# A change to a kernel

A Trainium2 kernel in raw Bass. Each change is traced through the code before it is run; then its result is given, and at the end why.

## The inputs

From the reference program:

~~~python
D_MODEL = 1024
BATCH = 1
SEQ = 256
DEPTH = 2
ATTN_HEADS = 8
HEAD_DIM = 64
ATTN_WIDTH = ATTN_HEADS * HEAD_DIM
LRU_BLOCKS = 8
LRU_BLOCK_W = 64
LRU_WIDTH = LRU_BLOCKS * LRU_BLOCK_W
MIX_WIDTH = ATTN_WIDTH + LRU_WIDTH
IN_COLS = 3 * ATTN_WIDTH + 2 * LRU_WIDTH
DILATED_PAIRS = ((128, 1), (512, 4), (2048, 16))
Q_BLOCK = 128
ROT_DIM = HEAD_DIM // 4
ROPE_THETA = 500000.0
ATTN_SCALE = 1.0 / math.sqrt(HEAD_DIM)
NEG_INF = -1e30
CONV_W = 4
LRU_C = 8.0
D_FF = 3584
N_EXPERTS = 8
TOP_K = 2
N_DENSE = (DEPTH + 1) // 2
N_MOE = DEPTH // 2
RMS_EPS = 1e-6
kernel_name = "hymba_dilated_rglru_moe_trunk"
_drawn_inputs = setup_inputs
def setup_inputs(seed: int = 0) -> dict:
    key = jax.random.key(seed)
    ks = jax.random.split(key, 26)
    f32 = jnp.float32
    def nrm(k, shape, fan_in):
        return jax.random.normal(k, shape, f32) * (fan_in ** -0.5)
    def gain(k, shape):
        return 1.0 + 0.02 * jax.random.normal(k, shape, f32)
    x = jax.random.normal(ks[0], (BATCH, SEQ, D_MODEL), f32)
    offset = jax.random.randint(ks[1], (BATCH, 1), 0, 4096, dtype=jnp.int32)
    positions = (offset + jnp.arange(SEQ, dtype=jnp.int32)[None, :]).astype(jnp.int32)
    u = jax.random.uniform(ks[2], (DEPTH, LRU_WIDTH), f32, 0.9, 0.999)
    a0 = u ** (1.0 / LRU_C)
    lru_lambda = jnp.log(a0) - jnp.log1p(-a0)
    return {
        "x": x,
        "positions": positions,
        "pre_mix_g": gain(ks[3], (DEPTH, D_MODEL)),
        "w_in": nrm(ks[4], (DEPTH, D_MODEL, IN_COLS), D_MODEL),
        "conv_w": nrm(ks[5], (DEPTH, CONV_W, LRU_WIDTH), CONV_W),
        "conv_b": 0.02 * jax.random.normal(ks[6], (DEPTH, LRU_WIDTH), f32),
        "w_rgate": nrm(ks[7], (DEPTH, LRU_BLOCKS, LRU_BLOCK_W, LRU_BLOCK_W), LRU_BLOCK_W),
        "b_rgate": 0.02 * jax.random.normal(ks[8], (DEPTH, LRU_WIDTH), f32),
        "w_igate": nrm(ks[9], (DEPTH, LRU_BLOCKS, LRU_BLOCK_W, LRU_BLOCK_W), LRU_BLOCK_W),
        "b_igate": 0.02 * jax.random.normal(ks[10], (DEPTH, LRU_WIDTH), f32),
        "lru_lambda": lru_lambda,
        "attn_out_g": gain(ks[11], (DEPTH, ATTN_WIDTH)),
        "lru_out_g": gain(ks[12], (DEPTH, LRU_WIDTH)),
        "w_out": nrm(ks[13], (DEPTH, MIX_WIDTH, D_MODEL), MIX_WIDTH),
        "post_mix_g": gain(ks[14], (DEPTH, D_MODEL)),
        "pre_ffn_g": gain(ks[15], (DEPTH, D_MODEL)),
        "post_ffn_g": gain(ks[16], (DEPTH, D_MODEL)),
        "dense_w_gate": nrm(ks[17], (N_DENSE, D_MODEL, D_FF), D_MODEL),
        "dense_w_up": nrm(ks[18], (N_DENSE, D_MODEL, D_FF), D_MODEL),
        "dense_w_down": nrm(ks[19], (N_DENSE, D_FF, D_MODEL), D_FF),
        "router_w": nrm(ks[20], (N_MOE, D_MODEL, N_EXPERTS), D_MODEL),
        "moe_w_gate": nrm(ks[21], (N_MOE, N_EXPERTS, D_MODEL, D_FF), D_MODEL),
        "moe_w_up": nrm(ks[22], (N_MOE, N_EXPERTS, D_MODEL, D_FF), D_MODEL),
        "moe_w_down": nrm(ks[23], (N_MOE, N_EXPERTS, D_FF, D_MODEL), D_FF),
    }
def setup_inputs(seed=0):
    import zlib
    import numpy as np
    out = dict(_drawn_inputs(seed))
    spreads = {}
    factors = {'b_rgate': 8.0, 'b_igate': 8.0}
    for name, (base, spread) in spreads.items():
        noise = np.random.default_rng([zlib.crc32(name.encode()), seed]).standard_normal(out[name].shape)
        drawn = base * np.exp(spread * noise) if base else spread * noise
        out[name] = __import__('jax').numpy.asarray(drawn.astype(out[name].dtype))
    for name, factor in factors.items():
        out[name] = (out[name] * factor).astype(out[name].dtype)
    return out
~~~

## The kernel

This version passes the check below. Parts that the changes do not touch are left out, as marked.

~~~python
from contextlib import ExitStack
import math
import numpy as np
import concourse.bass as bass
from concourse import mybir
F32 = mybir.dt.float32
F32R = mybir.dt.float32r
I32 = mybir.dt.int32
ALU = mybir.AluOpType
ACT = mybir.ActivationFunctionType
AX_X = mybir.AxisListType.X
P = 128
T = 256
TT = T // P
D = 1024
DK = D // P
LAYERS = 2
HEADS, DH = 8, 64
AW = HEADS * DH
LW = 512
LJ = LW // P
# ... lines 22 to 24 left out
FF = 3584
EXPERTS = 8
# ... lines 27 to 32 left out
AHEAD = 6
FC = UCOLS // DK
NCH = FF // FC
FPC = FC // P
EC = 512
ENC = FF // EC
ETC = EC // P
C = 128
NCHUNK = -(-T // C)
NCAND = (NCHUNK - 1) * EXPERTS
NEXTRA = (2 * T - 1) // C
NITEM = EXPERTS + NEXTRA
# ... lines 45 to 70 left out
PARAM_COLS = [("conv_w", LAYERS * LJ * TAPS),
              ("conv_b", LAYERS * LJ), ("b_rgate", LAYERS * LJ), ("b_igate", LAYERS * LJ),
# ... lines 73 to 79 stand in the diff
        out[name] = (at, at + n)
        at += n
    return out, at
PAR, NPAR = columns(PARAM_COLS)
CON, NCON = columns(CONST_COLS)
def constants():
    c = np.zeros((P, NCON), np.float32)
    p = np.arange(P)[:, None]
    def put(name, v):
        a, b = CON[name]
        c[:, a:b] = v
# ... lines 91 to 96 left out
    put("mask", np.where(count > 0, np.log(np.maximum(count, 1)) / SCALE, NEG))
# ... lines 98 to 103 stand in the diff
def stat(layer, which, tt):
    return (layer * 5 + which) * TT + tt
def build(nc, x, positions, consts, params, gains, gate_blocks, in_units, out_units,
          dense_gate, dense_up, dense_down, moe_gate, moe_up, moe_down, out):
    with ExitStack() as ctx:
        def sb(name, shape, dt=F32):
            return ctx.enter_context(nc.sbuf_tensor(name, shape, dt))
        def sem(name):
            return ctx.enter_context(nc.semaphore(name))
# ... lines 113 to 117 left out
        hT_hi = sb("hT_hi", [P, DK, T], F32R)
        hT_lo = sb("hT_lo", [P, DK, T], F32R)
        gain = sb("gain", [P, 3, D])
        qk = sb("qk", [P, TT, 2 * AW])
        y_sum = sb("y_sum", [P, TT, D])
        u_pad = sb("u_pad", [P, LJ, T + TAPS - 1])
        lru_y = sb("lru_y", [P, LJ, T])
# ... lines 125 to 127 left out
        lru_g = sb("lru_g", [P, LJ, T])
        act_hi = sb("act_hi", [P, 4, T], F32R)
        act_lo = sb("act_lo", [P, 4, T], F32R)
        blocks = sb("blocks", [P, 2, LJ, P])
        con = sb("con", [P, NCON])
        par = sb("par", [P, NPAR])
        rw_hi = sb("rw_hi", [P, DK, EXPERTS], F32R)
        rw_lo = sb("rw_lo", [P, DK, EXPERTS], F32R)
        ones = sb("ones", [P, P])
# ... lines 137 to 148 left out
        lg = sb("lg", [P, 6, TT, EXPERTS])
        top = sb("top", [P, 6, TT])
        gates = sb("gates", [P, TT, EXPERTS])
# ... lines 152 to 158 stand in the diff
        extra_i = sb("extra_i", [P, 1 + NEXTRA], I32)
        def flat(t):
            return t[:, :, :].rearrange("p a b -> p (a b)")
        v_at = hn[:, :, 0:AW]
        o_at = hn[:, :, AW:2 * AW]
        rot = flat(lru_g)[:, 0:4 * 2 * HEADS * HALF].rearrange("p (a h d) -> p a h d", a=4, d=HALF)
        masked = flat(lru_d)[:, 0:6 * P].rearrange("p (a c) -> p a c", a=2)
# ... lines 166 to 171 stand in the diff
        pick = flat(lru_g)[:, 0:TT * C].rearrange("p (t c) -> p t c", t=TT)
        pick_g = flat(lru_g)[:, TT * C:2 * TT * C].rearrange("p (t c) -> p t c", t=TT)
        pick_gT = flat(lru_g)[:, 2 * TT * C:2 * TT * C + T]
        q_hi, k_hi = act_hi, act_lo
        q_lo, k_lo = hT_lo[:, 0:LJ, :], hT_hi[:, 0:LJ, :]
        psum = ctx.enter_context(nc.psum_tensor("psum", [P, 8, 512], F32))
        ps = [psum[:, i, :] for i in range(8)]
        NORM_BANKS = (0, 1, 6, 7)
        def cc(name, a=None, b=None):
            lo, hi = CON[name]
            return con[:, lo + (a or 0):(lo + b) if b is not None else hi]
# ... lines 183 to 185 left out
        ident = cc("ident")
# ... lines 187 to 190 left out
        pre_gain_loaded = sem("pre_gain_loaded")
# ... lines 192 to 196 left out
        half_done = sem("half_done")
# ... lines 198 to 212 left out
        gelu_ready = sem("gelu_ready")
        gates_mm = sem("gates_mm")
        sigmoids = sem("sigmoids")
# ... lines 216 to 222 left out
        mixR_f32 = sem("mixR_f32")
        mixR_hi = sem("mixR_hi")
        mixR_ready = sem("mixR_ready")
        qk_evac = sem("qk_evac")
        v_evac = sem("v_evac")
        rot_ready = sem("rot_ready")
        qk_tr = sem("qk_tr")
        qkT_hi_ready = sem("qkT_hi_ready")
        qkT_ready = sem("qkT_ready")
# ... lines 232 to 235 left out
        probsT_ready = sem("probsT_ready")
# ... lines 237 to 245 left out
        prod_ready = sem("prod_ready")
# ... lines 247 to 252 stand in the diff
        mask_ready = sem("mask_ready")
        slots_mm = sem("slots_mm")
        routed = sem("routed")
        pick_ready = sem("pick_ready")
# ... lines 257 to 260 left out
        tok_hi_ready = sem("tok_hi_ready")
        tok_ready = sem("tok_ready")
# ... lines 263 to 269 left out
        @block.sync
# ... lines 271 to 276 stand in the diff
            for n, (kind, layer, i) in enumerate(PRE):
# ... lines 278 to 322 left out
        def _(pe):
            def product(dst, stationary, moving, start, stop):
                s_hi, s_lo = stationary
                m_hi, m_lo = moving
                pe.matmul(dst, s_hi, m_hi, start=start, stop=False)
                pe.matmul(dst, s_hi, m_lo, start=False, stop=False)
                return pe.matmul(dst, s_lo, m_hi, start=False, stop=stop)
# ... lines 330 to 333 left out
            def hT(k, a=0, b=T):
                return hT_hi[:, k, a:b], hT_lo[:, k, a:b]
# ... lines 336 to 349 left out
            def channels(n, bank, layer=None):
                for s in range(2):
# ... lines 352 to 354 left out
                    for j in range(2):
                        w = cols(half_at(2 * n + s), j * P, P, FC)
                        for k in range(4):
# ... lines 358 to 365 stand in the diff
                        for k in range(4):
                            mm = product(ps[bank + tt][:, at * FC:(at + 1) * FC],
                                         hT(4 * s + k, tt * P, (tt + 1) * P), w(k),
                                         start=(s == 0 and k == 0), stop=(s == 1 and k == 3))
                    mm.then_inc(half_done, 1)
# ... lines 371 to 381 left out
            def mixer(layer):
# ... lines 383 to 389 left out
                for h in range(2):
# ... lines 391 to 422 stand in the diff
                        pe.wait_ge(masked_ready, HEADS * layer + h - 1)
                    lo = (h % 2) * DH
# ... lines 425 to 429 left out
                    product(ps[h % 2][:, P:3 * P], q(P, T), k(0, T), start=True, stop=True).then_inc(scores_ready, 1)
                def turn(h):
                    pe.wait_ge(probs_ready, HEADS * layer + h + 1)
# ... lines 433 to 442 stand in the diff
                    pe.matmul(ps[7][:, d], pT[:, P:2 * P], v_at[:, 0, d], start=True, stop=False)
                    pe.matmul(ps[7][:, d], pT[:, 2 * P:3 * P], v_at[:, 1, d],
# ... lines 445 to 476 left out
            def dense():
                norm_transposes(0, PRE_FFN)
                for n, (kind, c) in enumerate(DENSE_UNITS):
# ... lines 480 to 490 left out
                    for s in range(2):
# ... lines 492 to 509 left out
                        mm.then_inc(half_done, 1)
            mixer(0)
            dense()
# ... lines 513 to 529 stand in the diff
                    for k in range(4):
                        for tt in range(TT):
                            mm = pe.matmul(ps[b][:, k * C:(k + 1) * C],
                                           hn[:, tt, (4 * b + k) * P:(4 * b + k + 1) * P], pick[:, tt, :],
                                           start=(tt == 0), stop=(tt == TT - 1))
                    mm.then_inc(gathered, 1)
# ... lines 536 to 539 left out
            with pe.Fori(0, extras + EXPERTS) as item:
                def turn_prod(c):
                    pe.wait_ge(prod_ready, item * ENC + (NCH + c + 1))
# ... lines 543 to 558 stand in the diff
                        h = 2 * (NPRE + n) + s
                        pe.wait_ge(lo_ready, item * (2 * NEU) + (h + 1))
# ... lines 561 to 573 left out
                        mm.then_inc(half_done, 1)
                    if (kind, c, i) == ("down", 0, 1):
                        pe.wait_ge(pick_g_ready, item + 1)
# ... lines 577 to 582 stand in the diff
                for o, bank in enumerate((2, 3, 6, 7)):
                    tt, half = o // 2, o % 2
                    pe.matmul(ps[bank], pick_gT[:, tt * P:(tt + 1) * P],
# ... lines 586 to 592 stand in the diff
                    act.wait_ge(cleared, 2)
# ... lines 594 to 604 left out
            def split_hi(h, item=None):
# ... lines 606 to 611 left out
                if h >= AHEAD:
# ... lines 613 to 620 stand in the diff
                if r >= 1:
# ... lines 622 to 632 left out
            def tokens_of(tt):
                return psum[:, 2 + 2 * tt:4 + 2 * tt, :].rearrange("p a b -> p (a b)")
# ... lines 635 to 640 stand in the diff
            def small_functions():
# ... lines 642 to 650 left out
            def mixer(layer):
# ... lines 652 to 663 left out
                for i in range(2):
                    act.wait_ge(half_done, 2 * (first + i + 3))
                    act.activation(lru_g[:, 2 * i:2 * i + 2, :], psum[:, 4 + 2 * i:6 + 2 * i, 0:T],
                                   ACT.Gelu_apprx_tanh).then_inc(gelu_ready, 1)
                    keep_up(first + i + 3)
# ... lines 669 to 675 stand in the diff
                act.wait_ge(sigmoids, LJ * (layer + 1))
# ... lines 677 to 685 left out
                act.activation(lru_a[:, :, :], lru_a[:, :, :], ACT.Sqrt).then_inc(sqrt_ready, 1)
# ... lines 687 to 704 stand in the diff
                        ins = act.activation(probs[:, h % 2, c], masked[:, h % 2, c], ACT.Exp, scale=SCALE,
                                             bias=negmax[:, h % 2, 2 + tt:3 + tt], accum_out=den[:, h, tt:tt + 1])
                    ins.then_inc(probs_ready, 1)
# ... lines 708 to 713 stand in the diff
                    for k in (2 * b, 2 * b + 1):
                        ins = act.activation(hT_hi[:, k, :], ps[b][:, (k % 2) * T:(k % 2 + 1) * T], ACT.Identity,
# ... lines 716 to 751 left out
            def tok_hi(first):
                for b in range(2):
                    act.wait_ge(gathered, first + (b + 1))
                    act.activation(hT_hi[:, 4 * b:4 * b + 4, 0:C], ps[b].rearrange("p (k c) -> p k c", k=4),
                                   ACT.Copy).then_inc(tok_hi_ready, 1)
# ... lines 757 to 759 left out
            with act.Fori(0, extras + EXPERTS) as item:
# ... lines 761 to 764 left out
                for n, (kind, c, i) in enumerate(EXPERT_UNITS):
                    if kind == "up" and i == 1:
                        act.wait_ge(half_done, item * (2 * NEU) + 2 * (NPRE + n + 1))
# ... lines 768 to 776 stand in the diff
                    if (kind, c, i) == ("down", ENC - 1, 1):
                        act.wait_ge(half_done, item * (2 * NEU) + 2 * (NPRE + NEU))
# ... lines 779 to 784 stand in the diff
        @block.vector
        def _(dve):
            links = [0]
            def link(ins):
                links[0] += 1
                ins.then_inc(dve_chain, 1)
                dve.wait_ge(dve_chain, links[0])
# ... lines 792 to 798 left out
            def keep_up(units, halves=AHEAD):
                while split_next[0] < 2 * units + halves:
                    split_lo(split_next[0])
                    split_next[0] += 1
            def minus(dst, value, hi):
                return dve.tensor_tensor(dst, value, hi.bitcast(F32), ALU.subtract)
# ... lines 805 to 808 left out
            def angles():
                dve.wait_ge(pos_loaded, 16)
                dve.wait_ge(consts_loaded, 16)
                link(dve.tensor_copy(top[:, 0, :], pos_i[:, :]))
                for tt in range(TT):
                    link(dve.tensor_scalar(small[:, 0, tt, :], cc("inv_freq"), top[:, 0, tt:tt + 1], None, ALU.mult))
                magic = 12582912.0
                link(dve.tensor_scalar(small[:, 1, :, :], small[:, 0, :, :], 1.0 / (2 * math.pi), None, ALU.mult))
                link(dve.tensor_scalar(small[:, 1, :, :], small[:, 1, :, :], magic, None, ALU.add))
                link(dve.tensor_scalar(small[:, 1, :, :], small[:, 1, :, :], magic, None, ALU.subtract))
                c1 = 6.28125
                c2 = 0.0019350051879882812
                c3 = 2 * math.pi - c1 - c2
                for c in (c1, c2, c3):
                    link(dve.scalar_tensor_tensor(out=small[:, 0, :, :], in0=small[:, 1, :, :], scalar=-c,
                                                  in1=small[:, 0, :, :], op0=ALU.mult, op1=ALU.add))
                lim = 3.1415925
                link(dve.tensor_scalar(small[:, 2, :, :], small[:, 0, :, :], -lim, lim, ALU.max, ALU.min))
                link(dve.tensor_scalar(small[:, 0, :, :], small[:, 0, :, :], math.pi / 2, None, ALU.add))
                link(dve.tensor_scalar(small[:, 1, :, :], small[:, 0, :, :], math.pi, -2 * math.pi, ALU.is_gt, ALU.mult))
                link(dve.tensor_tensor(small[:, 0, :, :], small[:, 0, :, :], small[:, 1, :, :], ALU.add))
                dve.tensor_scalar(small[:, 3, :, :], small[:, 0, :, :], -lim, lim, ALU.max,
                                  ALU.min).then_inc(angles_ready, 1)
# ... lines 832 to 837 left out
            def softplus_start():
                dve.wait_ge(params_loaded, 16)
                dve.scalar_tensor_tensor(out=sp[:, 0, :], in0=lam, scalar=-1.0, in1=lam, op0=ALU.mult,
                                         op1=ALU.max).then_inc(explam_ready, 1)
# ... lines 842 to 858 left out
            def normalise(layer, which):
                n = 2 * layer + (which == PRE_FFN)
                dve.wait_ge(pre_gain_loaded, 16 * (n + 1))
                for tt in range(TT):
                    r = stat(layer, which, tt)
# ... lines 864 to 873 stand in the diff
# ... lines 874 to 885 left out
            def rotate(layer, tt):
# ... lines 887 to 896 left out
                dve.tensor_tensor(t1, rot[:, 0, :, :], rot[:, 1, :, :], ALU.subtract)
                dve.tensor_tensor(t2, rot[:, 2, :, :], rot[:, 3, :, :], ALU.add).then_inc(rot_ready, 1)
# ... lines 899 to 904 stand in the diff
# ... lines 905 to 931 left out
                link(ins)
                dve.wait_ge(gelu_ready, 2 * (layer + 1))
# ... lines 934 to 940 stand in the diff
                dve.tensor_copy(qk[:, :, AW:2 * AW], psum[:, 6:8, :]).then_inc(qk_evac, 1)
                dve.wait_ge(qk_evac, 2 * (layer + 1))
                dve.wait_ge(rec_ready, layer + 1)
                for tt in range(TT):
                    if layer == 0:
# ... lines 946 to 954 stand in the diff
                    ins = dve.scalar_tensor_tensor(out=lru_y[:, j, :], in0=lru_y[:, j, :],
# ... lines 956 to 965 stand in the diff
                def mask_head(h):
                    dve.wait_ge(scores_ready, HEADS * layer + h + 1)
                    if h >= 2:
                        dve.wait_ge(probs_ready, HEADS * layer + h - 1)
                    dve.tensor_tensor_reduce(masked[:, h % 2, 0:P], ps[h % 2][:, 0:P], cc("mask", P, T), 1.0, 3 * NEG,
# ... lines 971 to 975 left out
                def turned(h):
# ... lines 977 to 983 stand in the diff
                    if h >= 1:
                        turned(h - 1)
                dve.wait_ge(probs_ready, HEADS * (layer + 1))
                link(dve.reciprocal(rden[:, :, :], den[:, :, :]))
                dve.wait_ge(pv_done, HEADS * (layer + 1))
# ... lines 989 to 993 left out
                for tt in range(TT):
                    r = stat(layer, ATTN, tt)
# ... lines 996 to 1001 stand in the diff
                    for k in (2 * b, 2 * b + 1):
                        ins = dve.scalar_tensor_tensor(out=hT_lo[:, k, :], in0=ps[b][:, (k % 2) * T:(k % 2 + 1) * T],
# ... lines 1004 to 1029 left out
            mixer(1)
# ... lines 1031 to 1038 stand in the diff
            def one_hot(logits, best, dst):
                link(dve.tensor_reduce(top[:, best, :], logits, AX_X, ALU.max))
# ... lines 1041 to 1048 left out
            dve.tensor_tensor(mask_te[:, :, :], lg[:, 1, :, :], lg[:, 3, :, :], ALU.add).then_inc(mask_ready, 1)
# ... lines 1050 to 1057 stand in the diff
            def one_hots(dst, item, gated, done):
                for tt in range(TT):
                    g = item_gate[:, tt, bass.ds(item, 1)] if gated else None
                    ins = dve.tensor_scalar(dst[:, tt, :], cc("iota", 0, C), item_slot[:, tt, bass.ds(item, 1)], g,
# ... lines 1062 to 1067 stand in the diff
            link(dve.tensor_tensor(top[:, 4, :], top[:, 3, :], top[:, 5, :], ALU.mult))
# ... lines 1069 to 1102 stand in the diff
                def turned_lo(c):
                    dve.wait_ge(act_hi_ready, item * ENC + (NCH + c + 1))
                    minus(act_lo[:, :, (c % 2) * P:(c % 2 + 1) * P], ps[6].rearrange("p (f c) -> p f c", f=ETC),
                          act_hi[:, :, (c % 2) * P:(c % 2 + 1) * P]).then_inc(act_ready, 1)
                for n, (kind, c, i) in enumerate(EXPERT_UNITS):
# ... lines 1108 to 1113 left out
                    if (kind, c, i) == ("gate", 1, 0):
                        dve.wait_ge(gathered, item * 2 + 2)
# ... lines 1116 to 1129 stand in the diff
                    dve.wait_ge(comb_ready, item * 4 + (o + 1))
                    dve.tensor_tensor(dst, dst, ps[bank], ALU.add).then_inc(comb_added, 1)
# ... lines 1132 to 1145 left out
        n, _, cols = w.shape
# ... lines 1147 to 1151 left out
        n, _, cols = w.shape
# ... lines 1153 to 1180 left out
~~~

## The check

Each version is built for the chip and then run in the instruction-level simulator with its race detector on. The run must end, and the outputs must be finite and agree with the reference within bounds. A version can fail by a data race, a semaphore race, a deadlock, NaN or inf, wrong values, a read of memory that it has not written, or a refusal by the build. The simulator fills memory that was never written with NaN and refuses most reads of bytes that still belong to an earlier tile.

## Change 1, to the kernel above

~~~diff
--- before.py
+++ after.py
@@ -73,7 +73,7 @@
               ("lru_lambda", LAYERS * LJ), ("attn_out_g", LAYERS * LJ), ("lru_out_g", LAYERS * LJ),
               ("router_w", DK * EXPERTS)]
 CONST_COLS = [("ident", P), ("tri", P), ("iota", P), ("mask", T), ("inv_freq", HALF),
-              ("first", EXPERTS), ("chunk0", NCAND), ("cand_e", NCAND)]
+              ("first", EXPERTS), ("chunk0", NCAND), ("cand_e", NCAND), ("nth", NEXTRA)]
 def columns(table):
     at, out = 0, {}
     for name, n in table:
@@ -98,6 +98,7 @@
     put("inv_freq", 500000.0 ** (-np.arange(HALF) / HALF))
     put("first", EXPERTS - np.arange(EXPERTS)[None, :])
     put("chunk0", (np.arange(NCAND) // EXPERTS + 1)[None, :] * C)
+    put("nth", np.arange(NEXTRA)[None, :] + 1)
     put("cand_e", (np.arange(NCAND) % EXPERTS)[None, :])
     return c
 PRE_MIX, ATTN, POST_MIX, PRE_FFN, POST_FFN = range(5)
@@ -152,7 +153,9 @@
         mask_te = sb("mask_te", [P, TT, EXPERTS])
         slot = sb("slot", [P, TT, EXPERTS])
         cnt = sb("cnt", [P, EXPERTS])
-        cand = sb("cand", [P, 6, NCAND])
+        cand = sb("cand", [P, 4, NCAND])
+        is_cand = sb("is_cand", [P, NEXTRA, NCAND])
+        cand_work = sb("cand_work", [P, TT, NEXTRA, NCAND])
         item_slot = sb("item_slot", [P, TT, NITEM + 1])
         item_gate = sb("item_gate", [P, TT, NITEM + 1])
         extra_f = sb("extra_f", [P, 1 + NEXTRA])
@@ -166,6 +169,7 @@
         probs = flat(lru_g)[:, 0:6 * P].rearrange("p (a c) -> p a c", a=2)
         probsT = flat(lru_a)[:, 0:6 * P].rearrange("p (a c) -> p a c", a=2)
         junk = flat(lru_b)
+        logitsT = flat(lru_g)[:, 0:T]
         silu = flat(lru_a).rearrange("p (a c) -> p a c", a=2)
         prod = flat(lru_b).rearrange("p (a c) -> p a c", a=2)
         ye = flat(lru_d)
@@ -247,6 +251,8 @@
         prod_tr = sem("prod_tr")
         act_hi_ready = sem("act_hi_ready")
         act_ready = sem("act_ready")
+        logitsT_ready = sem("logitsT_ready")
+        logitsT_copied = sem("logitsT_copied")
         logits_ready = sem("logits_ready")
         top_diff = sem("top_diff")
         exp_diff = sem("exp_diff")
@@ -271,6 +277,7 @@
         def _(sync):
             sync.dma_start(xs[:, 0, :], x[0]).then_inc(x_loaded[0], 16)
             sync.dma_start(xs[:, 1, :], x[1]).then_inc(x_loaded[1], 16)
+            sync.dma_start(gain[:, 0, :], gains[0:1].partition_broadcast(P)).then_inc(pre_gain_loaded, 16)
             sync.dma_start(con[:, :], consts).then_inc(consts_loaded, 16)
             sync.dma_start(par[:, :], params).then_inc(params_loaded, 16)
             source = {"gate": dense_gate, "up": dense_up, "down": dense_down}
@@ -358,8 +365,8 @@
                             mm = product(ps[bank + j][:, 0:T], w(k), hT(4 * s + k),
                                          start=(s == 0 and k == 0), stop=(s == 1 and k == 3))
                     mm.then_inc(half_done, 1)
-            def tokens(n, bank, at):
-                for s in range(2):
+            def tokens(n, bank, at, halves=(0, 1)):
+                for s in halves:
                     pe.wait_ge(lo_ready, 2 * n + s + 1)
                     w = cols(half_at(2 * n + s), 0, FC, FC)
                     for tt in range(TT):
@@ -391,32 +398,32 @@
                     pe.wait_ge(blocks_loaded[h], 16 * (layer + 1))
                 for j in range(LJ):
                     pe.wait_ge(conv_ready, LJ * layer + j + 1)
-                    if j >= 2:
-                        pe.wait_ge(sigmoids, LJ * layer + j - 1)
                     for g in range(2):
-                        mm = pe.matmul(ps[j % 2][:, g * T:(g + 1) * T], blocks[:, g, j, :], lru_y[:, j, :],
+                        mm = pe.matmul(ps[j][:, g * T:(g + 1) * T], blocks[:, g, j, :], lru_y[:, j, :],
                                        start=True, stop=True)
                     mm.then_inc(gates_mm, 1)
-                tokens(first + 4, 2, 0)
-                tokens(first + 5, 2, 1)
+                pe.wait_ge(gelu_ready, 2 * layer + 1)
+                tokens(first + 4, 4, 0)
+                tokens(first + 5, 4, 1)
                 pe.wait_ge(gelu_ready, 2 * (layer + 1))
                 tokens(first + 6, 6, 0)
                 tokens(first + 7, 6, 1)
-                tokens(first + 8, 4, 0)
-                tokens(first + 9, 4, 1)
+                pe.wait_ge(sigmoids, LJ * (layer + 1))
+                tokens(first + 8, 2, 0)
                 pe.wait_ge(rec2_ready, layer + 1)
                 for j in range(LJ):
                     mm = pe.matmul(ps[0][:, 0:T], ones[:, :], lru_d[:, j, :], start=(j == 0), stop=(j == LJ - 1))
                 mm.then_inc(ssR_ready, 1)
+                tokens(first + 9, 2, 1, (0,))
                 pe.wait_ge(rot_ready, TT * (layer + 1))
-                for b, bank in enumerate((2, 3, 6, 7)):
+                for b in range(4):
                     for t in (2 * b, 2 * b + 1):
                         for tt in range(TT):
-                            mm = pe.transpose(ps[bank][:, (t % 2) * T + tt * P:(t % 2) * T + tt * P + P],
+                            mm = pe.transpose(ps[4 + b][:, (t % 2) * T + tt * P:(t % 2) * T + tt * P + P],
                                               qk[:, tt, t * P:(t + 1) * P], ident)
                     mm.then_inc(qk_tr, 1)
+                tokens(first + 9, 2, 1, (1,))
                 pe.wait_ge(qkT_ready, 2 * (layer + 1))
-                pe.wait_ge(v_evac, layer + 1)
                 pe.wait_ge(rmsR_ready, layer + 1)
                 def scores(h):
                     if h >= 2:
@@ -433,10 +440,12 @@
                     if h >= 2:
                         pe.wait_ge(probsT_ready, HEADS * layer + h - 1)
                     for b in range(3):
-                        mm = pe.transpose(ps[2 + h % 2][:, b * P:(b + 1) * P], probs[:, h % 2, b * P:(b + 1) * P], ident)
+                        mm = pe.transpose(ps[4 + h % 2][:, b * P:(b + 1) * P], probs[:, h % 2, b * P:(b + 1) * P], ident)
                     mm.then_inc(probs_tr, 1)
                 def weigh(h):
                     pe.wait_ge(probsT_ready, HEADS * layer + h + 1)
+                    if h == 0:
+                        pe.wait_ge(v_evac, layer + 1)
                     d = slice(h * DH, (h + 1) * DH)
                     pT = probsT[:, h % 2, :]
                     pe.matmul(ps[6][:, d], pT[:, 0:P], v_at[:, 0, d], start=True, stop=True)
@@ -513,17 +522,21 @@
             mixer(1)
             norm_transposes(1, PRE_FFN)
             norm_wait(1, PRE_FFN, 1)
+            for k in range(DK):
+                mm = product(ps[4][0:EXPERTS, 0:T], (rw_hi[:, k, :], rw_lo[:, k, :]), hT(k),
+                             start=(k == 0), stop=(k == DK - 1))
+            mm.then_inc(logitsT_ready, 1)
+            pe.wait_ge(logitsT_copied, 1)
             for tt in range(TT):
-                for k in range(DK):
-                    mm = product(ps[4][:, tt * EXPERTS:(tt + 1) * EXPERTS], hT(k, tt * P, (tt + 1) * P),
-                                 (rw_hi[:, k, :], rw_lo[:, k, :]), start=(k == 0), stop=(k == DK - 1))
+                mm = pe.transpose(ps[5][:, tt * EXPERTS:(tt + 1) * EXPERTS],
+                                  logitsT[0:EXPERTS, tt * P:(tt + 1) * P], ident[0:EXPERTS, 0:EXPERTS])
             mm.then_inc(logits_ready, 1)
             pe.wait_ge(mask_ready, 1)
-            pe.matmul(ps[5][:, 0:EXPERTS], cc("tri"), mask_te[:, 0, :], start=True, stop=True)
-            pe.matmul(ps[5][:, EXPERTS:2 * EXPERTS], ones[:, :], mask_te[:, 0, :], start=True, stop=False)
-            pe.matmul(ps[5][:, EXPERTS:2 * EXPERTS], cc("tri"), mask_te[:, 1, :], start=False, stop=True)
-            pe.matmul(ps[5][:, 2 * EXPERTS:3 * EXPERTS], ones[:, :], mask_te[:, 0, :], start=True, stop=False)
-            pe.matmul(ps[5][:, 2 * EXPERTS:3 * EXPERTS], ones[:, :], mask_te[:, 1, :],
+            pe.matmul(ps[4][:, 0:EXPERTS], cc("tri"), mask_te[:, 0, :], start=True, stop=True)
+            pe.matmul(ps[4][:, EXPERTS:2 * EXPERTS], ones[:, :], mask_te[:, 0, :], start=True, stop=False)
+            pe.matmul(ps[4][:, EXPERTS:2 * EXPERTS], cc("tri"), mask_te[:, 1, :], start=False, stop=True)
+            pe.matmul(ps[4][:, 2 * EXPERTS:3 * EXPERTS], ones[:, :], mask_te[:, 0, :], start=True, stop=False)
+            pe.matmul(ps[4][:, 2 * EXPERTS:3 * EXPERTS], ones[:, :], mask_te[:, 1, :],
                       start=False, stop=True).then_inc(slots_mm, 1)
             def gather():
                 for b in range(2):
@@ -543,16 +556,15 @@
                     for f in range(ETC):
                         mm = pe.transpose(ps[6][:, f * C:(f + 1) * C], prod[:, c % 2, f * P:(f + 1) * P], ident)
                     mm.then_inc(prod_tr, 1)
-                pe.wait_ge(tok_ready, item * 2 + 2)
                 for n, (kind, c, i) in enumerate(EXPERT_UNITS):
+                    if (kind, c) == ("gate", 0):
+                        pe.wait_ge(tok_ready, item * 2 + (i + 1))
                     if (kind, c, i) == ("gate", 1, 0):
                         pe.wait_ge(comb_added, item * 4 + 1)
                     if (kind, c, i) == ("up", c, 0) and c >= 1:
                         turn_prod(c - 1)
-                    if (kind, c, i) == ("down", ENC - 1, 0):
+                    if (kind, c, i) == ("down", ENC - 2, 1):
                         turn_prod(ENC - 1)
-                        pe.wait_ge(pick_ready, item + 2)
-                        gather()
                     if kind == "down" and i == 0:
                         pe.wait_ge(act_ready, item * ENC + (NCH + c + 1))
                     for s in range(2):
@@ -577,6 +589,8 @@
                         for tt in range(TT):
                             mm = pe.transpose(ps[7][:, tt * P:(tt + 1) * P], pick_g[:, tt, :], ident)
                         mm.then_inc(pick_tr, 1)
+                pe.wait_ge(pick_ready, item + 2)
+                gather()
                 pe.wait_ge(pick_gT_ready, item + 1)
                 pe.wait_ge(ye_dve, item + 1)
                 pe.wait_ge(ye_act, item + 1)
@@ -586,7 +600,6 @@
                               ye[:, half * 512:(half + 1) * 512], start=True, stop=True).then_inc(comb_ready, 1)
         @block.scalar
         def _(act):
-            act.dma_start(gain[:, 0, :], gains[0:1].partition_broadcast(P)).then_inc(pre_gain_loaded, 16)
             act.dma_start(pos_i[:, :], positions).then_inc(pos_loaded, 16)
             def load_layer(layer):
                 if layer == 0:
@@ -613,8 +626,8 @@
                     act.wait_ge(half_done, done)
                 act.activation(w_hi[:, h % AHEAD, :], ring[:, n % RING, (h % 2) * HCOLS:(h % 2 + 1) * HCOLS],
                                ACT.Copy).then_inc(hi_ready, 1)
-            def keep_up(units):
-                while split_next[0] < 2 * units + AHEAD:
+            def keep_up(units, halves=AHEAD):
+                while split_next[0] < 2 * units + halves:
                     split_hi(split_next[0])
                     split_next[0] += 1
             def sumsq(r, rows):
@@ -635,6 +648,8 @@
             def norm_hi(layer, which):
                 n = 2 * layer + (which == PRE_FFN)
                 for b, bank in enumerate(NORM_BANKS):
+                    if n == 0 and b == 2:
+                        keep_up(0, 1)
                     act.wait_ge(norm_tr, 4 * n + b + 1)
                     act.activation(hT_hi[:, 2 * b:2 * b + 2, :], ps[bank].rearrange("p (a t) -> p a t", a=2),
                                    ACT.Copy).then_inc(hT_hi_ready, 1)
@@ -669,7 +684,7 @@
                 act.wait_ge(sp_ready, 1)
                 for j in range(LJ):
                     act.wait_ge(gates_mm, LJ * layer + j + 1)
-                    bank = ps[j % 2]
+                    bank = ps[j]
                     act.activation(lru_a[:, j, :], bank[:, 0:T], ACT.Sigmoid, bias=pc("b_rgate", layer * LJ + j))
                     act.activation(lru_b[:, j, :], bank[:, T:2 * T], ACT.Sigmoid,
                                    bias=pc("b_igate", layer * LJ + j)).then_inc(sigmoids, 1)
@@ -687,18 +702,20 @@
                 keep_up(first + 6)
                 act.wait_ge(rec_ready, layer + 1)
                 act.activation(lru_d[:, :, :], lru_y[:, :, :], ACT.Square).then_inc(rec2_ready, 1)
-                for i in range(7, 11):
+                for i in range(7, 10):
                     keep_up(first + i)
                 act.wait_ge(ssR_ready, layer + 1)
                 act.activation(lru_b[:, 0, :], ps[0][:, 0:T], ACT.Sqrt, bias=eps[:, :],
                                scale=1.0 / LW).then_inc(rmsR_ready, 1)
-                for i, (bank, hi) in enumerate(((2, q_hi), (6, k_hi))):
+                for i, (bank, hi) in enumerate(((4, q_hi), (6, k_hi))):
                     act.wait_ge(qk_tr, 4 * layer + 2 * (i + 1))
                     act.activation(hi[:, :, :],
                                    psum[:, bank:bank + 2, :].rearrange("p b (a t) -> p (b a) t", a=2),
                                    ACT.Copy).then_inc(qkT_hi_ready, 1)
                 act.wait_ge(mixR_f32, layer + 1)
                 act.activation(hT_hi[:, LJ:DK, :], lru_y[:, :, :], ACT.Copy).then_inc(mixR_hi, 1)
+                act.wait_ge(half_done, 2 * (first + 10))
+                act.activation(v_at, psum[:, 2:4, :], ACT.Copy).then_inc(v_evac, 1)
                 for h in range(HEADS):
                     act.wait_ge(masked_ready, HEADS * layer + h + 1)
                     for tt, c in enumerate((slice(0, P), slice(P, 3 * P))):
@@ -708,6 +725,7 @@
                 for tt in range(TT):
                     act.wait_ge(o_ready, TT * layer + tt + 1)
                     sumsq(stat(layer, ATTN, tt), o_at[:, tt, :])
+                keep_up(first + 10)
                 keep_up(first + 11)
                 for b in range(2):
                     act.wait_ge(o_tr, 2 * layer + b + 1)
@@ -768,9 +786,8 @@
                         act.activation(silu[:, c % 2, :], ps[2 * (c % 2)], ACT.Silu).then_inc(silu_ready, 1)
                     if kind == "gate" and i == 1 and c >= 1:
                         turned_hi(c - 1)
-                    if (kind, c, i) == ("down", ENC - 2, 1):
+                    if (kind, c, i) == ("down", ENC - 2, 0):
                         turned_hi(ENC - 1)
-                        tok_hi(item * 2 + 2)
                     if (kind, c, i) == ("down", 0, 1):
                         act.wait_ge(pick_tr, item + 1)
                         act.activation(pick_gT, ps[7][:, 0:T], ACT.Copy).then_inc(pick_gT_ready, 1)
@@ -779,6 +796,7 @@
                         act.activation(ye[:, 512:D], ps[5], ACT.Copy).then_inc(ye_act, 1)
                     for s in range(2):
                         split_hi(2 * (NPRE + n) + s + AHEAD, item)
+                tok_hi(item * 2 + 2)
             act.wait_ge(comb_added, (extras + EXPERTS) * 4 + 1)
             for tt in range(TT):
                 sumsq(stat(1, POST_FFN, tt), y_sum[:, tt, :])
@@ -864,10 +882,9 @@
                     dve.wait_ge(rstd_ready, r + 1)
                     dve.scalar_tensor_tensor(out=hn[:, tt, :], in0=xs[:, tt, :], scalar=rstd[:, r:r + 1],
                                              in1=gain[:, 0, :], op0=ALU.mult, op1=ALU.mult).then_inc(hn_ready, 1)
-                if n == 0:
-                    softplus_start()
-                    angles()
                 for b, bank in enumerate(NORM_BANKS):
+                    if n == 0 and b == 2:
+                        keep_up(0, 1)
                     dve.wait_ge(hT_hi_ready, 4 * n + b + 1)
                     minus(hT_lo[:, 2 * b:2 * b + 2, :], ps[bank].rearrange("p (a t) -> p a t", a=2),
                           hT_hi[:, 2 * b:2 * b + 2, :]).then_inc(hT_ready, 1)
@@ -899,6 +916,10 @@
             def mixer(layer):
                 first = PRE_AT[("in", layer, 0)]
                 normalise(layer, PRE_MIX)
+                if layer == 0:
+                    keep_up(first, 2)
+                    softplus_start()
+                    angles()
                 keep_up(first)
                 if layer == 0:
                     router_lo()
@@ -934,7 +955,7 @@
                 dve.tensor_tensor(lru_y[:, :, :], lru_a[:, :, :], lru_g[:, :, :], ALU.mult).then_inc(rec_ready, 1)
                 keep_up(first + 6)
                 dve.wait_ge(half_done, 2 * (first + 6))
-                dve.tensor_copy(qk[:, :, 0:AW], psum[:, 2:4, :]).then_inc(qk_evac, 1)
+                dve.tensor_copy(qk[:, :, 0:AW], psum[:, 4:6, :]).then_inc(qk_evac, 1)
                 keep_up(first + 7)
                 keep_up(first + 8)
                 dve.wait_ge(half_done, 2 * (first + 8))
@@ -946,9 +967,10 @@
                         dve.wait_ge(cs_ready, 1)
                     rotate(layer, tt)
                 keep_up(first + 9)
-                dve.wait_ge(half_done, 2 * (first + 10))
-                dve.tensor_copy(v_at, psum[:, 4:6, :]).then_inc(v_evac, 1)
-                keep_up(first + 10)
+                for i, (bank, hi, lo) in enumerate(((4, q_hi, q_lo), (6, k_hi, k_lo))):
+                    dve.wait_ge(qkT_hi_ready, 2 * layer + i + 1)
+                    minus(lo[:, :, :], psum[:, bank:bank + 2, :].rearrange("p b (a t) -> p (b a) t", a=2),
+                          hi[:, :, :]).then_inc(qkT_ready, 1)
                 dve.wait_ge(rmsR_ready, layer + 1)
                 link(dve.reciprocal(lru_b[:, 1, :], lru_b[:, 0, :]))
                 for j in range(LJ):
@@ -956,10 +978,6 @@
                                                    scalar=pc("lru_out_g", layer * LJ + j), in1=lru_b[:, 1, :],
                                                    op0=ALU.mult, op1=ALU.mult)
                 ins.then_inc(mixR_f32, 1)
-                for i, (bank, hi, lo) in enumerate(((2, q_hi, q_lo), (6, k_hi, k_lo))):
-                    dve.wait_ge(qkT_hi_ready, 2 * layer + i + 1)
-                    minus(lo[:, :, :], psum[:, bank:bank + 2, :].rearrange("p b (a t) -> p (b a) t", a=2),
-                          hi[:, :, :]).then_inc(qkT_ready, 1)
                 dve.wait_ge(mixR_f32, layer + 1)
                 dve.wait_ge(mixR_hi, layer + 1)
                 minus(hT_lo[:, LJ:DK, :], lru_y[:, :, :], hT_hi[:, LJ:DK, :]).then_inc(mixR_ready, 1)
@@ -977,7 +995,7 @@
                     dve.wait_ge(probs_tr, HEADS * layer + h + 1)
                     if h >= 2:
                         dve.wait_ge(pv_done, HEADS * layer + h - 1)
-                    dve.tensor_copy(probsT[:, h % 2, :], ps[2 + h % 2][:, 0:3 * P]).then_inc(probsT_ready, 1)
+                    dve.tensor_copy(probsT[:, h % 2, :], ps[4 + h % 2][:, 0:3 * P]).then_inc(probsT_ready, 1)
                 for h in range(HEADS + 1):
                     if h < HEADS:
                         mask_head(h)
@@ -996,6 +1014,7 @@
                     dve.wait_ge(rstd_ready, r + 1)
                     dve.tensor_scalar(o_at[:, tt, :], o_at[:, tt, :], rstd[:, r:r + 1], None,
                                       ALU.mult).then_inc(on_ready, 1)
+                keep_up(first + 10)
                 keep_up(first + 11)
                 for b in range(2):
                     dve.wait_ge(mixA_hi, 2 * layer + b + 1)
@@ -1031,8 +1050,10 @@
             dve.memset(y_sum[:, :, :], 0.0).then_inc(comb_added, 1)
             dve.memset(item_slot[:, :, :], -1.0)
             link(dve.memset(item_gate[:, :, :], 0.0))
+            dve.wait_ge(logitsT_ready, 1)
+            dve.tensor_copy(logitsT[0:EXPERTS, :], ps[4][0:EXPERTS, 0:T]).then_inc(logitsT_copied, 1)
             dve.wait_ge(logits_ready, 1)
-            link(dve.tensor_copy(lg[:, 0, :, :], ps[4][:, 0:TT * EXPERTS].rearrange("p (t e) -> p t e", t=TT)))
+            link(dve.tensor_copy(lg[:, 0, :, :], ps[5][:, 0:TT * EXPERTS].rearrange("p (t e) -> p t e", t=TT)))
             def col(i):
                 return top[:, i, :].unsqueeze(2).to_broadcast([P, TT, EXPERTS])
             first = cc("first").unsqueeze(1).to_broadcast([P, TT, EXPERTS])
@@ -1050,8 +1071,8 @@
             dve.tensor_tensor(top[:, 2, :], top[:, 1, :], top[:, 0, :], ALU.subtract).then_inc(top_diff, 1)
             dve.wait_ge(slots_mm, 1)
             dve.wait_ge(mask_ready, 1)
-            dve.tensor_copy(cnt[:, :], ps[5][:, 2 * EXPERTS:3 * EXPERTS])
-            link(dve.tensor_tensor(slot[:, :, :], ps[5][:, 0:TT * EXPERTS].rearrange("p (t e) -> p t e", t=TT),
+            dve.tensor_copy(cnt[:, :], ps[4][:, 2 * EXPERTS:3 * EXPERTS])
+            link(dve.tensor_tensor(slot[:, :, :], ps[4][:, 0:TT * EXPERTS].rearrange("p (t e) -> p t e", t=TT),
                                    mask_te[:, :, :], ALU.mult))
             link(dve.tensor_scalar(slot[:, :, :], slot[:, :, :], -1.0, None, ALU.add))
             link(dve.tensor_copy(item_slot[:, :, 0:EXPERTS], slot[:, :, :]))
@@ -1062,6 +1083,33 @@
                                             ALU.is_equal, *([ALU.mult] if gated else []))
                 ins.then_inc(done, 1)
             one_hots(pick, 0, False, pick_ready)
+            def tok_lo(first):
+                for b in range(2):
+                    dve.wait_ge(tok_hi_ready, first + (b + 1))
+                    minus(hT_lo[:, 4 * b:4 * b + 4, 0:C], ps[b].rearrange("p (k c) -> p k c", k=4),
+                          hT_hi[:, 4 * b:4 * b + 4, 0:C]).then_inc(tok_ready, 1)
+            def by_chunk(v):
+                return v.rearrange("p (m e) -> p m e", e=EXPERTS)
+            chunks = [P, NCHUNK - 1, EXPERTS]
+            link(dve.tensor_tensor(by_chunk(cand[:, 0, :]), cnt[:, :].unsqueeze(1).to_broadcast(chunks),
+                                   by_chunk(cc("chunk0")), ALU.is_gt))
+            link(dve.tensor_tensor_scan(cand[:, 1, :], ones[:, 0:NCAND], cand[:, 0, :], 0.0, ALU.mult, ALU.add))
+            dve.tensor_copy(extra_f[:, 0:1], cand[:, 1, NCAND - 1:NCAND])
+            link(dve.tensor_tensor(cand[:, 2, :], cand[:, 1, :], cand[:, 0, :], ALU.mult))
+            per_item = [P, NEXTRA, NCAND]
+            link(dve.tensor_tensor(is_cand[:, :, :], cand[:, 2, :].unsqueeze(1).to_broadcast(per_item),
+                                   cc("nth").unsqueeze(2).to_broadcast(per_item), ALU.is_equal))
+            link(dve.tensor_tensor(cand_work[:, 0, :, :], is_cand[:, :, :],
+                                   cc("cand_e").unsqueeze(1).to_broadcast(per_item), ALU.mult))
+            link(dve.tensor_reduce(extra_f[:, 1:], cand_work[:, 0, :, :], AX_X, ALU.add))
+            dve.tensor_copy(extra_i[:, :], extra_f[:, :]).then_inc(routed, 1)
+            for tt in range(TT):
+                link(dve.tensor_tensor(by_chunk(cand[:, 3, :]), slot[:, tt, :].unsqueeze(1).to_broadcast(chunks),
+                                       by_chunk(cc("chunk0")), ALU.subtract))
+                link(dve.tensor_tensor(cand_work[:, 0, :, :], is_cand[:, :, :],
+                                       cand[:, 3, :].unsqueeze(1).to_broadcast(per_item), ALU.mult))
+                link(dve.tensor_reduce(item_slot[:, tt, EXPERTS:NITEM], cand_work[:, 0, :, :], AX_X, ALU.add))
+            tok_lo(0)
             dve.wait_ge(exp_diff, 1)
             link(dve.tensor_scalar(top[:, 4, :], top[:, 3, :], 1.0, None, ALU.add))
             link(dve.reciprocal(top[:, 5, :], top[:, 4, :]))
@@ -1069,34 +1117,14 @@
             dve.tensor_tensor(lg[:, 4, :, :], lg[:, 1, :, :], col(5), ALU.mult)
             link(dve.tensor_tensor(lg[:, 5, :, :], lg[:, 3, :, :], col(4), ALU.mult))
             link(dve.tensor_tensor(gates[:, :, :], lg[:, 4, :, :], lg[:, 5, :, :], ALU.add))
-            dve.tensor_copy(item_gate[:, :, 0:EXPERTS], gates[:, :, :])
-            def tok_lo(first):
-                for b in range(2):
-                    dve.wait_ge(tok_hi_ready, first + (b + 1))
-                    minus(hT_lo[:, 4 * b:4 * b + 4, 0:C], ps[b].rearrange("p (k c) -> p k c", k=4),
-                          hT_hi[:, 4 * b:4 * b + 4, 0:C]).then_inc(tok_ready, 1)
-            tok_lo(0)
-            for m in range(NCHUNK - 1):
-                ins = dve.tensor_scalar(cand[:, 0, m * EXPERTS:(m + 1) * EXPERTS], cnt[:, :], float((m + 1) * C), None,
-                                        ALU.is_gt)
-            link(ins)
-            link(dve.tensor_tensor_scan(cand[:, 1, :], ones[:, 0:NCAND], cand[:, 0, :], 0.0, ALU.mult, ALU.add))
-            dve.tensor_copy(extra_f[:, 0:1], cand[:, 1, NCAND - 1:NCAND])
-            link(dve.tensor_tensor(cand[:, 2, :], cand[:, 1, :], cand[:, 0, :], ALU.mult))
-            for j in range(NEXTRA):
-                link(dve.tensor_scalar(cand[:, 3, :], cand[:, 2, :], float(j + 1), None, ALU.is_equal))
-                link(dve.tensor_tensor_reduce(cand[:, 4, :], cand[:, 3, :], cc("cand_e"), 1.0, 0.0, ALU.mult, ALU.add,
-                                              extra_f[:, j + 1:j + 2]))
-                for tt in range(TT):
-                    for m in range(NCHUNK - 1):
-                        cols = slice(m * EXPERTS, (m + 1) * EXPERTS)
-                        dve.scalar_tensor_tensor(out=cand[:, 4, cols], in0=slot[:, tt, :], scalar=float(-(m + 1) * C),
-                                                 in1=cand[:, 3, cols], op0=ALU.add, op1=ALU.mult)
-                        ins = dve.tensor_tensor(cand[:, 5, cols], gates[:, tt, :], cand[:, 3, cols], ALU.mult)
-                    link(ins)
-                    dve.tensor_reduce(item_slot[:, tt, EXPERTS + j:EXPERTS + j + 1], cand[:, 4, :], AX_X, ALU.add)
-                    link(dve.tensor_reduce(item_gate[:, tt, EXPERTS + j:EXPERTS + j + 1], cand[:, 5, :], AX_X, ALU.add))
-            dve.tensor_copy(extra_i[:, :], extra_f[:, :]).then_inc(routed, 1)
+            link(dve.tensor_copy(item_gate[:, :, 0:EXPERTS], gates[:, :, :]))
+            for tt in range(TT):
+                for m in range(NCHUNK - 1):
+                    ins = dve.tensor_tensor(cand_work[:, tt, :, m * EXPERTS:(m + 1) * EXPERTS],
+                                            is_cand[:, :, m * EXPERTS:(m + 1) * EXPERTS],
+                                            gates[:, tt, :].unsqueeze(1).to_broadcast([P, NEXTRA, EXPERTS]), ALU.mult)
+                link(ins)
+                link(dve.tensor_reduce(item_gate[:, tt, EXPERTS:NITEM], cand_work[:, tt, :, :], AX_X, ALU.add))
             dve.wait_ge(routed, 1)
             extras = dve.value_load(extra_i[0:1, 0:1], min_val=0, max_val=NEXTRA)
             with dve.Fori(0, extras + EXPERTS) as item:
@@ -1116,14 +1144,14 @@
                         one_hots(pick_g, item, True, pick_g_ready)
                     if (kind, c, i) == ("gate", 3, 0):
                         one_hots(pick, item + 1, False, pick_ready)
-                    if (kind, c, i) == ("down", ENC - 2, 1):
+                    if (kind, c, i) == ("down", ENC - 2, 0):
                         turned_lo(ENC - 1)
-                        tok_lo(item * 2 + 2)
                     if (kind, c, i) == ("down", ENC - 1, 1):
                         dve.wait_ge(half_done, item * (2 * NEU) + 2 * (NPRE + NEU))
                         dve.tensor_copy(ye[:, 0:512], ps[4]).then_inc(ye_dve, 1)
                     for s in range(2):
                         split_lo(2 * (NPRE + n) + s + AHEAD, item)
+                tok_lo(item * 2 + 2)
                 for o, bank in enumerate((2, 3, 6, 7)):
                     tt, half = o // 2, o % 2
                     dst = y_sum[:, tt, half * 512:(half + 1) * 512]
~~~

### Trace

1. The hunks in the diff's order.
- `CONST_COLS` and `constants` gain `nth`, `NEXTRA` columns.
- `cand` shrinks to 4 rows; `is_cand` and `cand_work` are new; `logitsT` is a view of `lru_g`; semaphores `logitsT_ready` and `logitsT_copied` appear.
- The first `gain` load moves from the act queue to the sync queue.
- PE `tokens` takes `halves`.
- PE mixer: gate products go to `ps[j]`; units first+4/5 to banks 4/5, first+8/9 to banks 2/3; unit first+9 is split around the q/k transposes, which now use banks 4 to 7; probability transposes use banks 4/5; the `v_evac` wait moves into `weigh(0)`.
- Router: logits are formed transposed in `ps[4]`, copied, turned into `ps[5]`; slots go to `ps[4]`.
- Expert loop: `tok_ready` waits split, `turn_prod(ENC - 1)` one unit earlier, `gather` after the loop.
- ACT: `keep_up` takes `halves`; an early split in `norm_hi`; `v_at` evacuation moves here from DVE; `tok_hi` goes to the loop end.
- DVE: `softplus_start` and `angles` move; the `minus` for q/k goes ahead of the `lru_y` scaling; the v copy and its wait go; candidate work is batched; `tok_lo` goes to the loop end.

2. Sizes. NCHUNK = 2, so NCAND = 8; NEXTRA = 511 // 128 = 3. `nth` adds 12 bytes. Per partition `cand` drops 64 bytes, `is_cand` adds 96 and `cand_work` 192. Growth is small.

3. Early split. At n == 0, b == 2, ACT runs `keep_up(0, 1)`: `split_next[0] < 1`, so only half 0, below AHEAD, with no slot to free. DVE splits half 0 at the same place. ACT's half 0 needs no later DVE work on the printed lines. DVE then runs `keep_up(first, 2)`, half 1, before `softplus_start()`. Does ACT wait for `explam_ready` before splitting half 1? The call of `small_functions` is in lines left out, so this stays open and carries no weight.

4. Gate banks. `ps[j]` for j = 0..3 with one `conv_ready` per j. The PE no longer waits on `sigmoids` between them, and no bank is reused among the four. Banks 2 and 3 are next written by `tokens(first + 8, 2, 0)`, after `pe.wait_ge(sigmoids, LJ * (layer + 1))`, so all four sigmoid reads are finished. `ps[0]` is next written after `rec2_ready`, later on ACT than the sigmoids. What held banks 2 and 3 before the gates is in left-out lines.

5. Banks 4 to 7. Gelu i = 0 reads banks 4/5 and raises `gelu_ready` to 2·layer+1, which the PE awaits before `tokens(first + 4, 4, 0)`; bank 6 awaits 2·(layer+1). DVE copies `psum[:, 4:6, :]` after half_done 2(first+6), and banks 6/7 after 2(first+8). The q/k transposes overwrite 4 to 7 after `rot_ready`, which DVE raises after both copies. That order holds.

6. Progress of unit first+9. With f = first, its halves are 2f+18 and 2f+19. DVE's `keep_up(first + 7)` splits below 2f+20, so both are ready. ACT's `keep_up(first + 9)` reaches half 2f+23, whose slot last held 2f+17, finished with unit f+8. The PE finishes f+8 before waiting on `rec2_ready`, and ACT raises that before its `keep_up` calls. No cycle shows.

7. Accumulation of unit first+9. Half 0 starts at k == 0 with `start`, half 1 ends with `stop`, in columns 256:512 of banks 2 and 3. The transposes between go to banks 4 to 7, and nothing starts a group in banks 2/3 meanwhile. By the Trainium skill's PSUM page a start clears the bank's written-bits and not its data, so unit first+8's finished columns survive.

8. What does half 1 read? In `tokens`, `hT(4 * s + k, ...)` with s = 1 reads chunks 4, 5, 6, 7 of `hT_hi` and `hT_lo`. Half 0 reads chunks 0 to 3. Now the writers: `q_lo = hT_lo[:, 0:LJ, :]` and `k_lo = hT_hi[:, 0:LJ, :]`, chunks 0 to 3, written by DVE after `qkT_hi_ready`, after ACT's wait on `qk_tr`. The PE raises `qk_tr` after half 0, and matmuls complete in program order, so those are safe.

9. The other writer is ACT: `act.wait_ge(mixR_f32, layer + 1)` then `act.activation(hT_hi[:, LJ:DK, :], lru_y...)`. LJ = 4 and DK = 8, so chunks 4 to 7: exactly what half 1 reads. Does anything put this after half 1? The PE order is transposes, `qk_tr`, then `tokens(first + 9, 2, 1, (1,))`. ACT waits for `qk_tr` 4(layer+1), copies q_hi and k_hi, then waits `mixR_f32`. DVE's path to `mixR_f32`: `keep_up(first + 9)`, two `minus` behind `qkT_hi_ready`, `rmsR_ready`, reciprocal, four products.
- `rmsR_ready` follows `ssR_ready`, raised before half 0.
- `keep_up(first + 9)` needs only unit f+8 finished (step 6).
- `qkT_hi_ready` follows `qk_tr`, which precedes half 1.
None carries half_done 2(first+10).

10. The wait exists, but too late: `act.wait_ge(half_done, 2 * (first + 10))` stands after the `hT_hi[:, LJ:DK, :]` write, before the v evacuation. Formerly DVE's `dve.wait_ge(half_done, 2 * (first + 10))` stood before the `lru_y` scaling, so `mixR_f32` implied half 1 was done; that line is removed. The engines run in parallel and synchronise only through semaphores, as the Trainium skill's big-picture page states. ACT's write to chunks 4 to 7 and the PE's reads are thus unordered. DVE's `minus(hT_lo[:, LJ:DK, :], ...)` behind `mixR_hi` has the same gap. It occurs in layer 0 already.

11. Remaining attention. Scores wait `qkT_ready` and `rmsR_ready`; probability transposes in 4/5 come after the PE's `qkT_ready` wait; `weigh(0)` waits `v_evac`, ahead of any `v_at` read. ACT raises `v_evac` before its head loop, so no cycle.

12. Router. The DVE copy of `ps[4][0:EXPERTS]` waits `logitsT_ready`; the turns wait `logitsT_copied`; the slot products enter `ps[4]` after `mask_ready`, later on DVE than the copy. `pick` overlaps `logitsT`, and its writes follow `logits_ready`. `nth` is filled by `put`.

13. Candidates. `is_cand` marks the j+1-th candidate; summing `is_cand * (slot - chunk0)` over 8 equals the old sum, and unused items give 0 as before. Each dependent step is linked.

14. Experts. `turn_prod(6)` precedes ("down", 5, 1); ACT and DVE handle it at ("down", 5, 0), with three units of split lead. `gather` stands after all units and before the combine; `tok_hi`, `tok_lo` follow the loop on their engines. No cycle shows.

15. Forecast. The unordered write of `hT_hi` chunks 4 to 7 against the PE's half 1 of unit first+9 is on printed lines and is met in layer 0's mixer, ahead of router and experts. Timing may leave values intact, but the race detector should report it. The unseen `small_functions` placement is a lesser risk of deadlock.

Verdict before the run: it fails with a data race (chance of passing: 6 in 100).

### Result

The version failed with a data race.

~~~text
RaceCondition: Single-core race (core 0)
WRITE(hT_hi) without proper synchronization with prior op READ(hT_hi) which is PE instruction #502, but this WRITE is only synchronized with PE instructions through #500.
Prior Instruction I-1331 :  PE Matmult out=[dt.float32@psum_set+1280:[[4096, 128], [1, 256]]] in=[dt.float32r@w_lo_set+1024:[[6144, 128], [1, 256]], dt.float32r@hT_hi_set+1024:[[2048, 128], [1, 128]]] start_tensor_calc=False stop_tensor_calc=False tile_size=(128, 128) tile_position=(0, 0) 
Current Instruction I-5279 : ACT Activation wait:S[mixR_f32]>=1 out=[dt.float32r@hT_hi_set+1024:[[2048, 128], [1, 1024]]] in=[dt.float32@lru_y_set:[[1024, 128], [1, 1024]], 0, 1, 0] func=ActivationFunctionType.Copy  update:S[mixR_hi]++1
~~~

## Trying a fix

Steps 9 and 10 found it: PE #502, beyond the synchronized #500, reads `hT_hi` from 1024, chunk 4, for `psum` 1280, bank 2; I-5279 overwrites it after only `mixR_f32`>=1. The `half_done` wait must precede that write; `mixR_hi` then also covers DVE's `hT_lo` write.

~~~diff
--- before.py
+++ after.py
@@ -714,6 +714,6 @@
                                    ACT.Copy).then_inc(qkT_hi_ready, 1)
                 act.wait_ge(mixR_f32, layer + 1)
+                act.wait_ge(half_done, 2 * (first + 10))
                 act.activation(hT_hi[:, LJ:DK, :], lru_y[:, :, :], ACT.Copy).then_inc(mixR_hi, 1)
-                act.wait_ge(half_done, 2 * (first + 10))
                 act.activation(v_at, psum[:, 2:4, :], ACT.Copy).then_inc(v_evac, 1)
                 for h in range(HEADS):
~~~

The moved wait puts half 1 of unit first+9 before the `hT_hi` write, and `mixR_hi` carries that order to DVE's `hT_lo` write. The PE needs only `lo_ready` 2f+20 there, already supplied by `keep_up(first + 7)`, so no cycle arises. No count or memory changes. The remaining risk is a second fault hidden in the router, the candidate arithmetic or the moved gather, where the printed lines show none. Chance of passing: 87 in 100.

The patched version passed the check.

The patched version passed, so the race is gone in both layers' mixers and no second fault showed; it was not run on a chip. The patch cures the fault and gives up the unsafe overlap of half 1 with ACT's copy and with DVE's `hT_lo` write. One word in the try's cause is false: "after only `mixR_f32`>=1". ACT had already waited for `qk_tr`, which the PE raises before that half.

## Why change 1 failed

The rule that decides is the message's own: a write by one engine needs synchronization after another engine's earlier read of the same bytes.

In the original kernel DVE's `dve.wait_ge(half_done, 2 * (first + 10))` stood ahead of the `lru_y` scaling that raises `mixR_f32`, so ACT's copy inherited that order.

A chip would be exposed too: the Trainium skill's big-picture page says engines synchronise only through semaphores and calls unsynced access to one memory a real hazard. Whether values come out wrong there was not run.

The trace in hindsight. The forecast was right, and by the true cause. Steps 8 to 10 decided it and hold. Step 3 left the place of `small_functions` open, as its lines are left out; the patched version keeps those splits, so its pass settles that deadlock doubt in the simulator. Step 4 likewise left the earlier holders of banks 2 and 3 open, and the pass reports no fault there. Step 7's columns 256:512 rest on `UCOLS`, left out; the message's 1280 and count 256 agree. The `hT_lo` gap of step 10 is unnamed by the message; in the patched version DVE's wait on `mixR_hi` closes it.

To carry over. When a change moves or removes a completion wait, list every access that the old wait covered through program order or a semaphore raised after it, and check that each one that conflicts with the awaited work is still ordered after it.
